# A change to a kernel

A Trainium2 kernel in Tile. Each change is traced through the code before it is run; then its result is given, and at the end why.

## The inputs

From the reference program:

~~~python
D_MODEL = 1024
BATCH = 1
SEQ = 512
DEPTH = 1
HEAD_DIM = 64
RET_HEADS = 8
DSA_HEADS = 8
RET_WIDTH = RET_HEADS * HEAD_DIM
DSA_WIDTH = DSA_HEADS * HEAD_DIM
MIX_WIDTH = RET_WIDTH + DSA_WIDTH
IDX_HEADS = 8
IDX_DIM = 64
TOPK_MAX = 256
RET_CHUNK = 128
Q_BLOCK = 128
D_FF = 2816
CONV_WIDTH = 3
ROPE_THETA = 10000.0
EPS = 1e-6
IN_SIZES = (RET_WIDTH, RET_WIDTH, RET_WIDTH, RET_WIDTH,
            DSA_WIDTH, HEAD_DIM, HEAD_DIM,
            IDX_HEADS * IDX_DIM, IDX_DIM, IDX_HEADS)
IN_WIDTH = 4 * RET_WIDTH + DSA_WIDTH + 2 * HEAD_DIM + IDX_HEADS * IDX_DIM + IDX_DIM + IDX_HEADS
DEPTH_2 = 2
N_A_LAYERS = DEPTH_2 // 2
N_B_LAYERS = DEPTH_2 - N_A_LAYERS
HGRN_EXPAND = 128
HGRN_HEADS = D_MODEL // HGRN_EXPAND
HGRN_DK = HGRN_EXPAND
HGRN_DV = D_MODEL // HGRN_HEADS
HGRN_D_KEY = HGRN_HEADS * HGRN_DK
HGRN_D_VAL = HGRN_HEADS * HGRN_DV
HGRN_CHUNK = 64
NSA_HEADS = 16
NSA_KV_HEADS = 4
NSA_GROUP = NSA_HEADS // NSA_KV_HEADS
N_BRANCH = 3
CMP_BLOCK = 32
def setup_inputs(seed=0):
    out = dict(first_inputs(seed))
    for name, value in second_inputs(seed + 1).items():
        if name != "x":
            out[name + "_2"] = value
    return out
def setup_inputs(seed=0):
    import zlib
    import numpy as np
    out = dict(_drawn_inputs(seed))
    spreads = {}
    factors = {'mix_norm_post': 3.308,
     'ffn_norm_pre': 3.174,
     'ffn_norm_post': 4.669,
     'conv_b': 6.691,
     'ada_b_2': 3.399,
     'norm_mix_2': 8.0,
     'norm_ffn_2': 8.0,
     'hgrn_out_norm_2': 8.0,
     'kv_ada_b_2': 8.0,
     'kv_norm_2': 27.059,
     'nsa_k_norm_2': 25.988,
     'cmp_pos_2': 30.129,
     'nsa_q_norm_2': 27.963}
    for name, (base, spread) in spreads.items():
        noise = np.random.default_rng([zlib.crc32(name.encode()), seed]).standard_normal(out[name].shape)
        drawn = base * np.exp(spread * noise) if base else spread * noise
        out[name] = __import__('jax').numpy.asarray(drawn.astype(out[name].dtype))
    for name, factor in factors.items():
        out[name] = (out[name] * factor).astype(out[name].dtype)
    return out
~~~

## The kernel

This version passes the check below. Parts that the changes do not touch are left out, as marked.

~~~python
from contextlib import ExitStack
import numpy as np
import concourse.bass as bass
import concourse.tile as tile
from concourse import mybir
from concourse._compat import with_exitstack
F32 = mybir.dt.float32
F32R = mybir.dt.float32r
BF16 = mybir.dt.bfloat16
U8 = mybir.dt.uint8
AF = mybir.ActivationFunctionType
ALU = mybir.AluOpType
AX = mybir.AxisListType
P = 128
S = 512
D = 1024
NT = S // P
KD = D // P
# ... lines 19 to 60 left out
def body(ctx: ExitStack, tc: tile.TileContext, A: dict, out: bass.AP, dbg=None, stop=None):
    nc = tc.nc
    PSUM = bass.MemoryType.PSUM
    V, SC, G, T = nc.vector, nc.scalar, nc.gpsimd, nc.tensor
# ... lines 65 to 68 left out
    def pool(stack, name, bufs=1, space=None, side="left"):
        kw = {"side": side, "reuse_waits": "tile"} if space is None else {"space": space}
        return stack.enter_context(tc.tile_pool(name=nm(name), bufs=bufs, **kw))
    def mk(p, shape, dt=F32, tag=None, bufs=None):
        tag = tag or nm("t")
        kw = {} if bufs is None else {"bufs": bufs}
        return p.tile(list(shape), dt, tag=tag, name=nm(tag), **kw)
    def dump(name, aps):
        if dbg is not None and name in dbg:
            for i, a in enumerate(aps):
                nc.sync.dma_start(dbg[name][i], a)
    cp = pool(ctx, "const")
    wp = pool(ctx, "weights")
    stAda = ExitStack()
    ap_ = pool(stAda, "ada", side="right")
    sp = pool(ctx, "small")
    ps_state = {}
    def psum(**sizes):
# ... lines 87 to 90 left out
        ps_state["pools"] = {
            n: st.enter_context(tc.tile_pool(name=nm("ps" + n), bufs=b, space=PSUM, reuse_waits="tile"))
            for n, b in sizes.items()}
        assert sum(sizes.values()) <= 8
    def bank(tag="bank"):
        return mk(ps_state["pools"][tag], [P, 512], tag=tag)
# ... lines 97 to 102 left out
    x0 = [mk(xpl, [P, D]) for _ in range(NT)]
    ident = mk(cp, [P, P])
    nc.sync.dma_start(ident, A["ident"])
# ... lines 106 to 108 left out
    V.tensor_copy(identb, ident)
# ... lines 110 to 120 left out
    at = {}
    def addrows(name, ap):
        at[name] = sum(r.shape[0] for r in rows)
        rows.append(ap.rearrange("(r p) -> r p", p=P))
# ... lines 125 to 142 left out
    def load_rows(g):
# ... lines 144 to 149 left out
            a, b = max(pos, g * P), min(pos + n, (g + 1) * P)
            if a < b:
                nc.sync.dma_start(rt[a - g * P:b - g * P, :], r[a - pos:b - pos, :])
            pos += n
        b = bank()
        T.transpose(b[:, :P], rt, ident)
        V.tensor_copy(cols[:, g * P:(g + 1) * P], b[:, :P])
    def col(name, k=0, n=1):
# ... lines 158 to 163 stand in the diff
            raw = mk(wp, [P, WN], tag="wraw", bufs=3)
            o = 0
            r3 = raw[:, :kk * n].rearrange("p (k n) -> p k n", n=n)
            for v in views:
# ... lines 168 to 175 stand in the diff
                lo[:, :kk * n].rearrange("p (k n) -> p k n", n=n))
    last_lo = [None]
    PRIO = 600
    n_inst = [-200]
    def dense_T(act, w, cranges, evac, tag="acc"):
        n = sum(c1 - c0 for c0, c1 in cranges)
        K = len(act)
        if n > 256:
            accs = [bank(tag)[:, :n] for _ in range(NT)]
        else:
            two = [bank(tag) for _ in range(2)]
            accs = [two[t // 2][:, (t % 2) * 256:(t % 2) * 256 + n] for t in range(NT)]
        step = max(1, WN // n)
        for kp in range(0, K, step):
            kk = min(step, K - kp)
            hi, lo = load_w([w[kp * P:(kp + kk) * P, c0:c1] for c0, c1 in cranges], kk, n)
            for t in range(NT):
                ts_ = slice(t * P, (t + 1) * P)
                for j in range(kk):
                    ah, al = act[kp + j]
                    first, last = kp + j == 0, kp + j == K - 1
                    odd = n <= 256 and t % 2 == 1
                    T.matmul(accs[t], ah[:, ts_], hi[:, j, :], start=first and not odd, stop=False, skip_group_check=odd)
                    T.matmul(accs[t], ah[:, ts_], lo[:, j, :], start=False, stop=False, skip_group_check=odd)
                    T.matmul(accs[t], al[:, ts_], hi[:, j, :], start=False, stop=last, skip_group_check=odd)
# ... lines 201 to 208 stand in the diff
        K = len(act)
        npc = -(-K // 8)
        step = -(-K // npc)
        for kp in range(0, K, step):
            kk = min(step, K - kp)
            yield (kp, kk) + load_w([w[kp * P:(kp + kk) * P, c0:c0 + n]], kk, n)
    def dense_F(act, w, c0, n=P, tag="acc", split=False):
        a = bank(tag)[:n]
        if split:
            pieces = list(pieces_F(act, w, c0, n))
            for h in HALVES:
                for piece in pieces:
                    dense_piece(act, piece, (a[:, h], h, h.start == 0))
        else:
            for piece in pieces_F(act, w, c0, n):
                dense_piece(act, piece, (a, slice(0, S), True))
                fill()
        return a
    def dense_halves(act, w, chunks, evac, tag="acc"):
        pieces = {c: list(pieces_F(act, w, c * P, P)) for c in chunks}
        for n, h in enumerate(HALVES):
            for c in chunks:
                a = bank(tag)[:, :HALF]
# ... lines 232 to 234 left out
    def dense_piece(act, piece, part):
        K = len(act)
        kp, kk, hi, lo = piece
        a, h, own = part
        for j in range(kk):
# ... lines 240 to 242 left out
            T.matmul(a, hi[:, j, :], ah, start=k == 0 and own, stop=False, skip_group_check=not own)
            T.matmul(a, hi[:, j, :], al, start=False, stop=False, skip_group_check=not own)
            T.matmul(a, lo[:, j, :], ah, start=False, stop=k == K - 1, skip_group_check=not own)
# ... lines 246 to 248 left out
    def fill():
        for _ in range(rate[0]):
# ... lines 251 to 256 left out
    def ada_block(w, c0, done):
        box = {}
# ... lines 259 to 275 left out
    def ada_mod(key, w, bias, gain, nw):
        c = mk(cp, [P, nw, KD], tag=key + "c")
        def colblock(which, half):
            def done(a):
# ... lines 280 to 283 left out
                dst = c[:, which, o:o + 4]
# ... lines 285 to 298 left out
    def rsq(dst, ss, n, width, parts=P):
        V.tensor_scalar(dst, ss, 1.0 / width, EPS, op0=ALU.mult, op1=ALU.add)
        G.tensor_tensor(dst, dst, mhalf[:parts, :n], ALU.pow)
    def new_act(stack, side="right"):
        fp = pool(stack, "act", side=side)
        hi = mk(fp, [P, KD, S], F32R, tag="acthi")
        lo = mk(fp, [P, KD, S], F32R, tag="actlo")
        return [(hi[:, k, :], lo[:, k, :]) for k in range(KD)], hi, lo
    class Stats:
        def __init__(self, pl):
            self.pl, self.acc, self.b, self.n = pl, None, [None, None], [0, 0]
        def add(self, src):
            sq = mk(self.pl, [P, S], tag="sq", bufs=2)
            SC.activation(sq, src, AF.Square)
            if self.acc is None:
                self.acc = sq
            else:
                new = mk(self.pl, [P, S], tag="sqa", bufs=2)
                G.tensor_tensor(new, self.acc, sq, ALU.add)
                self.acc = new
        def total(self, h, src, last):
            if self.b[h] is None:
                self.b[h] = bank()
            b = self.b[h]
            for t in range(2):
                T.matmul(b[:, HALF + t:HALF + t + 1], src[:, t * P:(t + 1) * P], ones,
                         start=self.n[h] == 0 and t == 0, stop=last, skip_group_check=True)
            self.n[h] += 1
        def part(self, h, src, last):
            sq = mk(self.pl, [P, HALF], tag="sqh", bufs=4)
            SC.activation(sq, src, AF.Square)
            if self.n[h] == 0 and self.acc is not None:
                self.total(h, self.acc[:, HALVES[h]], False)
            self.total(h, sq, last)
        def rstd(self, h):
            b = self.b[h]
            r = mk(sp, [P, 2], tag="rstd", bufs=2)
            rsq(r, b[:, HALF:HALF + 2], 2, D)
            for t in range(2):
                T.matmul(b[:, t * P:(t + 1) * P], r[:, t:t + 1].to_broadcast([P, P]), ident, start=True, stop=True)
            return b[:, :HALF]
    def norm_act(act, pl, h, rs, scale, shift=None):
        hs = HALVES[h]
        for k in range(KD):
            hi, lo = act[k][0][:, hs], act[k][1][:, hs]
            y = mk(pl, [P, HALF], tag="ymod", bufs=4)
            V.scalar_tensor_tensor(y, xF[:, k, hs], scale(k), rs, op0=ALU.mult, op1=ALU.mult)
            pool_lo = k % 2 == 1
            if shift is not None and pool_lo:
                y2 = mk(pl, [P, HALF], tag="ymod", bufs=4)
                SC.activation(y2, y, AF.Identity, bias=shift(k))
                y = y2
            if shift is None or pool_lo:
                SC.copy(hi, y)
                (G if pool_lo else V).tensor_tensor(lo, y, hi, ALU.subtract)
            else:
                SC.activation(hi, y, AF.Identity, bias=shift(k))
                V.scalar_tensor_tensor(lo, y, shift(k), hi, op0=ALU.add, op1=ALU.subtract)
    def mod_act(act, pl, h, rs, key):
        m = have[key]
        norm_act(act, pl, h, rs, lambda k: m[:, 1, k:k + 1], lambda k: m[:, 0, k:k + 1])
# ... lines 360 to 365 stand in the diff
            T.transpose(b[:, k * P:(k + 1) * P], src[:, k * P:(k + 1) * P], ident)
        sl = (slice(None), slice(k0, k0 + n), slice(t * P, (t + 1) * P))
        split_ps(hi[sl], lo[sl], b[:, :n * P].rearrange("p (k n) -> p k n", k=n))
    def rope(dst, src, tab, tmp, H):
        c = tab[:, 0:1, :].to_broadcast([P, H, 64])
        V.tensor_tensor(dst, src, c, ALU.mult)
        for a, b in ((0, 32), (32, 0)):
            s = tab[:, 1:2, a:a + 32].to_broadcast([P, H, 32])
            V.tensor_tensor(tmp[:, :, a:a + 32], src[:, :, b:b + 32], s, ALU.mult)
        G.tensor_tensor(dst, dst, tmp, ALU.add)
    def stack_q(pl, src, tag, bufs=2):
        b = bank()
        for p in range(2):
            T.transpose(b[:, p * P:(p + 1) * P], src[:, p * P:(p + 1) * P], ident)
        q = mk(pl, [P, 4, P], F32R, tag=tag, bufs=bufs)
        q4 = q.rearrange("p (pr two) t -> p pr two t", two=2)
        b3 = b[:, :2 * P].rearrange("p (pr t) -> p pr t", pr=2)
        for par in range(2):
            ps = b3[par * 64:par * 64 + 64]
# ... lines 385 to 392 stand in the diff
            if 0 <= step + 6 < n and len(units[step + 6]) > 4:
                units[step + 6][4]()
            for k in range(3):
                u = step - LAG[k]
                if 0 <= u < n and units[u][k] is not None:
                    units[u][k]()
# ... lines 399 to 408 stand in the diff
            T.matmul(l[:, :n], q[:, h, :], kh[:, :n], start=True, stop=False)
            T.matmul(l[:, :n], q[:, h, :], kl[:, :n], start=False, stop=False)
            if mask is None:
# ... lines 412 to 437 stand in the diff
            T.transpose(b[:, t * P:(t + 1) * P], srcs(t), ident)
        kh = mk(pl, [P, S], F32R, tag=tag + "h")
        kl = mk(pl, [P, S], F32R, tag=tag + "l")
        split_ps(kh, kl, b)
        return kh, kl
    def bc(ap, H, n, parts=P):
        return ap.unsqueeze(2).to_broadcast([parts, H, n])
    def heads(ap, d=64):
        return ap.rearrange("p (h d) -> p h d", d=d)
    stP, stO = ExitStack(), ExitStack()
    with ExitStack() as st:
        pl = pool(st, "norm")
        r = mk(sp, [P, 4], tag="rstd", bufs=2)
        ss = mk(sp, [P, 4], tag="ss0")
        for t in range(NT):
            jk = mk(pl, [P, D], tag="jk", bufs=2)
            SC.activation(jk, x0[t], AF.Square, accum_out=ss[:, t:t + 1])
        rsq(r, ss, 4, D)
        for k in range(KD):
            b = bank("acc")
            for t in range(NT):
                T.transpose(b[:, t * P:(t + 1) * P], x0[t][:, k * P:(k + 1) * P], ident)
            (SC.copy if k % 2 else V.tensor_copy)(xF[:, k, :], b)
        load_rows(0)
        act, hi, lo = new_act(stP)
        for h in range(2):
            b = bank()
            for t in range(2):
                T.matmul(b[:, t * P:(t + 1) * P], r[:, 2 * h + t:2 * h + t + 1].to_broadcast([P, P]), ident,
                         start=True, stop=True)
            norm_act(act, pl, h, b[:, :HALF], lambda k: col("mix_pre", k))
    stX.close()
    w_in = A["w_in"][0]
# ... lines 471 to 477 stand in the diff
        nc.sync.dma_start(ret, A["ret"])
        bd = mk(mp, [P, P])
        nc.sync.dma_start(bd, A["bd"])
        def roped(t, ps, r, H):
            tm = mk(tp, [P, 512], tag="rt", bufs=1)
            rope(heads(r), heads(ps), rope1[:, t], heads(tm[:, :H * 64]), H)
        def to_F(t, r, dsts):
            b = bank()
            n = r.shape[-1] // P
            for p in range(n):
                T.transpose(b[:, p * P:(p + 1) * P], r[:, p * P:(p + 1) * P], ident)
            for j, d in enumerate(dsts):
                SC.copy(d[:, :, t * P:(t + 1) * P],
# ... lines 491 to 504 stand in the diff
            load_rows(g)
        with tc.issue_after(last_lo[0].ins):
            V.tensor_copy(csil, col("c", 0, KD))
        SC.activation(csil, csil, AF.Silu)
        akh, akl = stack_k(mp, lambda t: ak2[t].rearrange("p a d -> p (a d)"), "ak")
        ikF = mk(mp, [P, S])
        b = bank()
        for t in range(NT):
            T.transpose(b[:, t * P:(t + 1) * P], ik2[t].rearrange("p a d -> p (a d)"), ident)
        SC.copy(ikF, b)
        iqF = [mk(mp, [P, 2, S], tag="F4", bufs=4) for _ in range(2)]
        def ev_iq(t, ps):
            r = mk(tp, [P, 512], tag="rr", bufs=2)
# ... lines 518 to 520 left out
        def ev_aq(t, ps):
            roped(t, ps, aqr[t], 8)
            G.tensor_scalar(aqr[t], aqr[t], 0.125, 0.0, op0=ALU.mult, op1=ALU.add)
        masks = [trib]
        def index_tile(i):
            n = (i + 1) * P
            sc = mk(tp, [P, S], tag="isc", bufs=1)
            for h in range(8):
                l = bank()
                pr, par = divmod(h, 2)
                hs = slice(par * 64, par * 64 + 64)
                T.matmul(l[:, :n], iqF[pr // 2][hs, pr % 2, i * P:(i + 1) * P], ikF[hs, :n], start=True, stop=True)
                rl = mk(tp, [P, S], tag="rel", bufs=2)
                SC.activation(rl[:, :n], l[:, :n], AF.Relu)
                w = iw[i][:, h:h + 1]
                if h == 0:
                    G.tensor_scalar(sc[:, :n], rl[:, :n], w, 0.0, op0=ALU.mult, op1=ALU.add)
                else:
                    V.scalar_tensor_tensor(sc[:, :n], rl[:, :n], w, sc[:, :n], op0=ALU.mult, op1=ALU.add)
            V.tensor_tensor(sc[:, n - P:n], sc[:, n - P:n], tri, ALU.add)
            for r in range(16):
                m8 = mk(sp, [P, 8], tag="m8", bufs=2)
                V.max(m8, sc[:, :n])
                V.match_replace(sc[:, :n], m8, sc[:, :n], GONE)
            mb = mk(mp, [P, S], BF16)
            V.tensor_scalar(mb[:, :n], sc[:, :n], -2e38, NEG, op0=ALU.is_gt, op1=ALU.mult)
            masks.append(mb)
        def sparse_tile(i):
            units = []
            for g in range(2):
# ... lines 551 to 575 stand in the diff
            rqF = mk(mp, [P, 2, S], tag="F4", bufs=4)
            rkF = mk(mp, [P, 2, S], tag="F4", bufs=4)
            kz = [mk(mp, [P, 256], tag=f"kz{t}", bufs=1) for t in range(NT - 1)]
            rv = [mk(mp, [P, 256], tag=f"rv{t}", bufs=1) for t in range(NT)]
            def ev_qk(t, ps):
                r = mk(tp, [P, 512], tag="rr", bufs=2)
                roped(t, ps, r, 8)
                to_F(t, r, [rqF, rkF])
                if t < NT - 1:
                    G.tensor_tensor(heads(kz[t]), heads(r[:, 256:512]), bc(ret[:, 4 * hf:4 * hf + 4], 4, 64), ALU.mult)
            dense_T(act, w_in, [(c0, c0 + 256), (512 + c0, 512 + c0 + 256)], ev_qk)
            def ev_vg(t, ps):
                SC.copy(rv[t], ps[:, 0:256])
                SC.activation(mix[t][:, c0:c0 + 256], ps[:, 256:512], AF.Silu)
            dense_T(act, w_in, [(1024 + c0, 1024 + c0 + 256), (1536 + c0, 1536 + c0 + 256)], ev_vg)
            return rqF, rkF, kz, rv
        def retain(hf, rqF, rkF, kz, rv):
            c0 = hf * 256
            R = mk(mp, [P, 2, P], tag="R", bufs=2)
            for c in range(NT):
                cs = slice(c * P, (c + 1) * P)
                sT = mk(tp, [P, 4, P], tag="sT", bufs=1)
                for par in range(2):
                    hs = slice(par * 64, par * 64 + 64)
                    b = bank()
                    b3 = b[:, :2 * P].rearrange("p (h n) -> p h n", h=2)
                    for pr in range(2):
                        T.matmul(b3[:, pr, :], rkF[hs, pr, cs], rqF[hs, pr, cs], start=True, stop=True)
                    V.tensor_tensor(sT.rearrange("p (pr two) n -> p pr two n", two=2)[:, :, par, :], b3,
                                    dec[:, 4 * hf:4 * hf + 4, :].rearrange("p (pr two) n -> p pr two n", two=2)[:, :, par, :],
                                    ALU.mult)
                po = bank()
                for h in range(4):
                    T.matmul(po[:, h * 64:(h + 1) * 64], sT[:, h, :], rv[c][:, h * 64:(h + 1) * 64],
                             start=True, stop=True)
                o = mk(tp, [P, 256], tag="ro", bufs=2)
                if c > 0:
                    for p in range(2):
                        T.matmul(po[:, 256 + p * P:256 + (p + 1) * P], rqF[:, p, cs], R[:, p, :], start=True, stop=True)
                    V.tensor_tensor(heads(o), heads(po[:, 256:512]), bc(ret[:, 8 + 4 * hf:12 + 4 * hf], 4, 64), ALU.mult)
                    V.tensor_tensor(o, po[:, 0:256], o, ALU.add)
                else:
                    SC.copy(o, po[:, 0:256])
                if c < NT - 1:
                    pS = bank()
# ... lines 621 to 624 left out
                    bd3 = bd.unsqueeze(1).to_broadcast([P, 2, P])
                    if c == 0:
                        V.tensor_tensor(R, pS3, bd3, ALU.mult)
                    else:
                        sm_ = mk(tp, [P, 2, P], tag="rsm", bufs=1)
                        V.tensor_tensor(sm_, pS3, bd3, ALU.mult)
                        G.tensor_tensor(R, R, bc(ret[:, 16 + 2 * hf:18 + 2 * hf], 2, P), ALU.mult)
                        V.tensor_tensor(R, R, sm_, ALU.add)
                sq = mk(tp, [P, 512], tag="rt", bufs=1)
                SC.activation(sq[:, :256], o, AF.Square)
                ss = mk(sp, [P, 16], tag="ss16", bufs=4)
                V.tensor_reduce(ss[:, 0:4], heads(sq[:, :256]), axis=AX.X, op=ALU.add)
                rsq(ss[:, 8:12], ss[:, 0:4], 4, 64)
                V.tensor_tensor(heads(o), heads(o), bc(ss[:, 8:12], 4, 64), ALU.mult)
                G.tensor_tensor(mix[c][:, c0:c0 + 256], mix[c][:, c0:c0 + 256], o, ALU.mult)
        dense_T(act, w_in, [(2048, 2560)], ev_aq)
        index_tile(1)
        sparse_tile(0)
        index_tile(2)
        sparse_tile(1)
        p0 = project(0)
        retain(0, *p0)
        index_tile(3)
        sparse_tile(2)
        p1 = project(1)
# ... lines 650 to 660 stand in the diff
        return
    def branch(act, w, pl, gain, tail):
        f = mk(pl, [P, KD, S])
        st_f = Stats(pl)
        for c in range(KD - tail):
            ps = dense_F(act, w, c * P)
            SC.copy(f[:, c, :], ps)
            st_f.add(ps)
        out = []
        def evac(h, hs, c, ps):
            SC.copy(f[:, c, hs], ps)
            st_f.part(h, ps, c == KD - 1)
            if c < KD - 1:
# ... lines 674 to 676 left out
            for c in range(KD):
                V.scalar_tensor_tensor(f[:, c, hs], f[:, c, hs], col(gain, c), rs, op0=ALU.mult, op1=ALU.mult)
                e = V if c % 2 else G
                e.tensor_tensor(xF[:, c, hs], xF[:, c, hs], f[:, c, hs], ALU.add)
                stx.part(h, xF[:, c, hs], c == KD - 1)
            out.append(stx.rstd(h))
        dense_halves(act, w, range(KD - tail, KD), evac)
        return out
    stF, stA = ExitStack(), ExitStack()
    act2, hi, lo = new_act(stA, "left")
    pl = pool(stF, "wout")
    rs = branch(act, A["w_out"][0], pl, "mix_post", 4)
    stO.close()
# ... lines 690 to 693 left out
    dumpF = lambda name: dump(name, [xF[:, :, t * P:(t + 1) * P] for t in range(NT)])
# ... lines 695 to 700 left out
    def hidden(pl, s, hid):
        hi = mk(pl, [P, S], F32R)
        lo = mk(pl, [P, S], F32R)
        split_ps(hi, lo, s)
        hid.append((hi, lo))
    stF = ExitStack()
    pl = pool(stF, "ffn", side="right")
    w_up = A["w_up"][0]
    hid = []
    for j in range(NFF):
        rate[0] = int(j >= 4)
        ys = []
        for c in (j, j + NFF):
            ps = dense_F(act, w_up, c * P, split=j < 2)
            y = mk(pl, [P, S], tag="cy", bufs=4)
            SC.activation(y, ps, AF.Identity, scale=col("conv_w2", c), bias=col("conv_b", c))
# ... lines 717 to 730 left out
    act, hi, lo = new_act(stP)
# ... lines 732 to 754 left out
        pl = pool(stF, "ffn", side="right")
# ... lines 756 to 768 left out
    stO = ExitStack()
    with ExitStack() as st:
# ... lines 771 to 795 left out
        def gates2(fr, qr):
# ... lines 797 to 799 left out
            pr = mk(ht, [P, W2], tag="hp", bufs=1)
# ... lines 801 to 807 left out
        def levels2(fr, k, q, e, pr, ins):
# ... lines 809 to 816 left out
            for x in range(2):
                b = bank()
                b3 = b.rearrange("p (c n) -> p c n", c=4)
                for c in range(NT):
                    cs = slice(x * S + c * P, x * S + (c + 1) * P)
# ... lines 822 to 825 left out
            for n in range(9):
                m = 1 << n
                nb = W2 // (2 * m)
# ... lines 829 to 843 left out
                for x in range(2):
                    b = bank()
                    ax = a[:, x * S:(x + 1) * S]
                    if n < 7:
                        b3 = b.rearrange("p (c n) -> p c n", c=4)
                        for c in range(NT):
                            cs = slice(c * P, (c + 1) * P)
# ... lines 851 to 868 left out
        def values2(p, aD, a1, a2):
            for x in range(2):
                po = bank()
                hs = slice((2 * p + x) * P, (2 * p + x + 1) * P)
# ... lines 873 to 895 left out
        def gate(cb, g, ins):
            with after(ins):
                sg = []
                for r in g:
                    s_ = mk(ht, [P, W2], tag="hk" if r is g[0] else "he", bufs=1)
# ... lines 901 to 912 left out
        fr, qr = project2(0, True)
        for p in range(4):
# ... lines 915 to 920 left out
            if p < 3:
                fr, qr = project2(p + 1)
            if p == 2:
                g0 = gate_in(0)
            if p == 3:
                g1 = gate_in(1)
                stP.close()
                act, hi, lo = new_act(stO)
# ... lines 929 to 933 left out
    def mixer_out(act, stO, w, key, nxt):
        stF, stA = ExitStack(), ExitStack()
        act2, hi, lo = new_act(stA, "left")
        pl = pool(stF, "mout")
# ... lines 938 to 961 left out
    act, hi, lo = new_act(stK)
    for h in range(2):
        SC.copy(rsS[:, HALVES[h]], rs[h])
# ... lines 965 to 971 left out
    with ExitStack() as st:
        kp_ = pool(st, "nsakv")
        gq = mk(kp_, [P, 64])
        nc.sync.dma_start(gq, A["nsa_q_norm_2"][0].partition_broadcast(P))
        V.tensor_scalar(gq, gq, 0.125, None, op0=ALU.mult)
        gk = []
        for j in range(3):
            gk.append(mk(kp_, [P, 64]))
            nc.sync.dma_start(gk[j], A["nsa_k_norm_2"][j].partition_broadcast(P))
        cmpm = mk(kp_, [P, NT, 32])
        nc.sync.dma_start(cmpm, A["cmpm"])
        cmpb = mk(kp_, [P, NT, 32], BF16)
        V.tensor_scalar(cmpb, cmpm, 1.0, 1e30, op0=ALU.subtract, op1=ALU.mult)
        rope2 = mk(kp_, [P, NT, 2, 64])
        nc.sync.dma_start(rope2, A["rope2"])
        kst = {}
        vsel = {}
        stQ, stO = ExitStack(), ExitStack()
        def head_norm(ps, H, dst, gain, tmp):
            n = ps.shape[0]
            SC.activation(tmp, ps, AF.Square)
            ss = mk(sp, [P, 16], tag="ss16", bufs=4)
            V.tensor_reduce(ss[:n, 0:H], heads(tmp), axis=AX.X, op=ALU.add)
            rsq(ss[:n, 8:8 + H], ss[:n, 0:H], H, 64, n)
            V.tensor_tensor(dst, heads(ps), bc(ss[:n, 8:8 + H], H, 64, n), ALU.mult)
            G.tensor_tensor(dst, dst, gain[:n].unsqueeze(1).to_broadcast([n, H, 64]), ALU.mult)
        with ExitStack() as st2:
            qn = pool(st2, "qnorm")
            stT = ExitStack()
            tp = pool(stT, "kvtmp")
            psum(acc=4, bank=2, cmp=2)
            w = A["nsa_w_kv_2"]
            pos = mk(tp, [32, 2, 2, 64])
            for j in range(2):
                for dup in range(2):
                    nc.sync.dma_start(pos[:, j, dup, :], A["cmp_pos_2"][j])
            posT = mk(tp, [P, 2, 32])
            b = bank()
            for j in range(2):
                T.transpose(b[:, j * 32:(j + 1) * 32], pos[:, j].rearrange("p a d -> p (a d)"), ident[:32, :32])
# ... lines 1012 to 1019 stand in the diff
                blocks.append(x2)
                G.memset(x2[64:128, :, S - 16:], 0.0)
                for pr in range(2):
                    ps = dense_F(act, w, j * 256 + pr * P)
                    for par in range(2):
                        h = 2 * pr + par
                        src = ps[par * 64:par * 64 + 64, :]
                        V.tensor_tensor(x2[0:64, h, :].rearrange("p (c r) -> p c r", r=16),
                                        src.rearrange("p (c r) -> p c r", r=16),
                                        posT[0:64, j, 0:16].unsqueeze(1).to_broadcast([64, 32, 16]), ALU.add)
                        V.tensor_tensor(x2[64:128, h, 0:S - 16].rearrange("p (c r) -> p c r", r=16),
                                        src[:, 16:].rearrange("p (c r) -> p c r", r=16),
# ... lines 1032 to 1040 stand in the diff
                    rope(k2[t][:, :, 0, :], heads(kn), rope2[:, t], heads(tm), 4)
                    SC.copy(k2[t][:, :, 1, :], k2[t][:, :, 0, :])
                dense_T(act, w, [(c0, c0 + 512)], ev_kv)
                for h in range(4):
                    kst[name, h] = stack_k(kp_, lambda t: k2[t][:, h].rearrange("p a d -> p (a d)"), f"{name}{h}")
            for j, x2 in enumerate(blocks):
                w1 = A["cmp_w1_2"][j].rearrange("(half r d) n -> half d r n", half=2, d=64)
# ... lines 1048 to 1054 stand in the diff
                        for mc in range(2):
                            T.matmul(pc[mc][:, :124].rearrange("p (h c) -> p h c", h=4),
                                     w1t[:, r, mc * P:(mc + 1) * P], x2v[:, :, 0:31, r0 + r],
                                     start=r0 + r == 0, stop=r0 + r == 15)
                w2 = mk(tp, [P, 2, 64], tag="w2c")
                nc.sync.dma_start(w2, A["cmp_w2_2"][j].rearrange("(k p) n -> p k n", p=P))
                hidc = mk(tp, [P, 2, 124], tag="hidc")
                for mc in range(2):
                    SC.activation(hidc[:, mc, :], pc[mc][:, :124], AF.Silu)
                b = bank()
                if j == 0:
                    for mc in range(2):
                        T.matmul(b[:124, :64], hidc[:, mc, :], w2[:, mc, :], start=mc == 0, stop=mc == 1)
                    kc2 = mk(tp, [124, 2, 64])
                    tm = mk(tp, [P, 256], tag="ktm", bufs=2)
                    head_norm(b[:124, :64], 1, kc2[:, 0:1, :], gk[0], tm[:124, :64])
                    V.tensor_copy(kc2[:, 1, :], kc2[:, 0, :])
                    b2 = bank()
                    T.transpose(b2[:, :124], kc2.rearrange("p a d -> p (a d)"), ident[:124, :124])
                    split_ps(kch[:, :, :31], kcl[:, :, :31], b2[:, :124].rearrange("p (h c) -> p h c", h=4))
                    zz = mk(tp, [P, 4])
                    V.memset(zz, 0.0)
                    V.tensor_copy(kch[:, :, 31], zz)
                    V.tensor_copy(kcl[:, :, 31], zz)
                else:
                    for g in range(4):
# ... lines 1081 to 1095 stand in the diff
        wq = A["nsa_w_q_2"][0]
        ps = dense_F(act, wq, D, 48)
        sg = mk(tq, [48, S], tag="p", bufs=4)
        SC.activation(sg, ps, AF.Sigmoid)
        b = bank()
        for t in range(NT):
            T.transpose(b[:, t * 48:(t + 1) * 48], sg[:, t * P:(t + 1) * P], ident[:48, :48])
        V.tensor_copy(gts.rearrange("p t n -> p (t n)"), b[:, :NT * 48])
        units = []
        qpl = {}
        def query(g):
            qpl[g] = [mk(qp, [P, 256], tag=f"qpl{t}", bufs=2) for t in range(NT)]
            def ev_q(t, ps):
                tm = mk(tq, [P, 256], tag="qtm", bufs=2)
                head_norm(ps, 4, heads(qpl[g][t]), gq, tm)
# ... lines 1111 to 1116 stand in the diff
            def pre():
                qro = mk(tq, [P, 256], tag="qro", bufs=2)
                tm = mk(tq, [P, 256], tag="qtm", bufs=2)
                rope(heads(qro), heads(qpl[g][i]), rope2[:, i], heads(tm), 4)
                box["qp"] = stack_q(tq, qpl[g][i], "qs", 4)
                box["qr"] = stack_q(tq, qro, "qs", 4)
            def cmp_scores():
                qs = box["qp"]
                l = bank("l")
                l3 = l[:, :P].rearrange("p (h c) -> p h c", h=4)
                for h in range(4):
                    T.matmul(l3[:, h, :], qs[:, h, :], kch[:, g, :], start=True, stop=False)
                    T.matmul(l3[:, h, :], qs[:, h, :], kcl[:, g, :], start=False, stop=False)
                    T.matmul(l3[:, h, :], identb, cmpb[:, i, :], start=False, stop=True)
                box["ms"] = ms = mk(sp, [P, 16], tag="ms", bufs=2)
                V.tensor_reduce(ms[:, 0:4], l3, axis=AX.X, op=ALU.max)
                box["pcm"] = pcm = mk(tq, [P, 4, 32], tag="pcm", bufs=2)
                V.tensor_tensor(pcm, l3, bc(ms[:, 0:4], 4, 32), ALU.subtract)
                SC.activation(pcm, pcm, AF.Exp)
                V.tensor_tensor(pcm, pcm, cmpm[:, i:i + 1, :].to_broadcast([P, 4, 32]), ALU.mult)
                V.tensor_reduce(ms[:, 4:8], pcm, axis=AX.X, op=ALU.add)
# ... lines 1138 to 1181 stand in the diff
            for i in range(NT):
                us = nsa_units(g, i)
                if g < 3 and i == 2:
                    f0 = us[0][0]
# ... lines 1186 to 1196 stand in the diff
    dumpF("x3")
    if stop == "x3":
        stA.close()
        return
    stF = ExitStack()
    hid = swiglu(1, act, stA, stF)
    op = pool(stF, "out")
    gate = have["m3"]
    for c in range(KD):
        ps = dense_F(hid, A["ffn_w_out_2"][1], c * P)
        V.scalar_tensor_tensor(xF[:, c, :], ps, gate[:, 2, c:c + 1], xF[:, c, :], op0=ALU.mult, op1=ALU.add)
        b = bank()
        for t in range(NT):
            T.transpose(b[:, t * P:(t + 1) * P], xF[:, c, t * P:(t + 1) * P], ident)
        o = mk(op, [P, S], tag="out", bufs=2)
        SC.copy(o, b)
# ... lines 1213 to 1220 left out
def kernel(**inputs):
# ... lines 1222 to 1230 left out
    out = nc.dram_tensor("out_0_dram", (1, S, D), F32, kind="ExternalOutput").ap()
# ... lines 1232 to 1235 left out
~~~

## The check

Each version is built for the chip and then run in the instruction-level simulator with its race detector on. The run must end, and the outputs must be finite and agree with the reference within bounds. A version can fail by a data race, a semaphore race, a deadlock, NaN or inf, wrong values, a read of memory that it has not written, or a refusal by the build. The simulator fills memory that was never written with NaN and refuses most reads of bytes that still belong to an earlier tile. Tile gives a tile its slot at its first write; tiles of one tag take their slots in the order in which the code first writes them, while other ready work may be reordered; a deadlock over slots is found when the kernel is built.

## Change 1, to the kernel above

~~~diff
--- before.py
+++ after.py
@@ -158,6 +158,7 @@
         return cols[:, at[name] + k: at[name] + k + n]
     csil = mk(cp, [P, KD])
     WN = 1024
+    WB = 4
     def load_w(views, kk, n):
         with tc.high_priority(min(PRIO, max(1, n_inst[0]))):
             n_inst[0] += 40
@@ -168,8 +169,8 @@
                 w = v.shape[-1]
                 nc.sync.dma_start(r3[:, :, o:o + w], v.rearrange("(k p) n -> p k n", p=P))
                 o += w
-            hi = mk(wp, [P, WN], F32R, tag="whi", bufs=4)
-            lo = mk(wp, [P, WN], F32R, tag="wlo", bufs=4)
+            hi = mk(wp, [P, WN], F32R, tag="whi", bufs=WB)
+            lo = mk(wp, [P, WN], F32R, tag="wlo", bufs=WB)
             SC.copy(hi[:, :kk * n], raw[:, :kk * n])
             last_lo[0] = V.tensor_tensor(lo[:, :kk * n], raw[:, :kk * n], hi[:, :kk * n], ALU.subtract)
         return (hi[:, :kk * n].rearrange("p (k n) -> p k n", n=n),
@@ -201,8 +202,6 @@
             fill()
         for t in range(NT):
             evac(t, accs[t])
-    HALF = S // 2
-    HALVES = (slice(0, HALF), slice(HALF, S))
     HALF = S // 2
     HALVES = (slice(0, HALF), slice(HALF, S))
     def pieces_F(act, w, c0, n):
@@ -360,6 +359,9 @@
     def split_ps(hi, lo, src):
         SC.copy(hi, src)
         V.tensor_tensor(lo, src, hi, ALU.subtract)
+    def split_sb(hi, lo, src):
+        SC.copy(hi, src)
+        G.tensor_tensor(lo, src, hi, ALU.subtract)
     def transposed_part(hi, lo, src, t, k0, n):
         b = bank()
         for k in range(n):
@@ -385,8 +387,7 @@
             SC.copy(q4[0:64, :, par, :], ps)
             V.tensor_tensor(q4[64:128, :, par, :], ps, q4[0:64, :, par, :], ALU.subtract)
         return q
-    flip = [0]
-    LAG = (0, 2, 4)
+    LAG = (0, 3, 5)
     def run_units(units):
         n = len(units)
         for step in range(-6, n + LAG[-1] + 1):
@@ -399,10 +400,11 @@
             u = step - LAG[2]
             if 0 <= u < n and len(units[u]) > 3 and units[u][3] is not None:
                 units[u][3]()
-    def head_unit(pl, i, qs, h, kk, val, mask, po, sm, nb):
+    def head_pair(pl, i, qs, pr, kk, val, mask, scale, po, first, last, nb):
         n = (i + 1) * P
         box = {}
-        def scores():
+        def scores(par):
+            h = 2 * pr + par
             kh, kl = kk()
             q = qs()
             l = bank("l" if "l" in ps_state["pools"] else "bank")
@@ -412,26 +414,41 @@
                 T.matmul(l[:, n - P:n], identb, trib, start=False, stop=True)
             else:
                 T.matmul(l[:, :n], identb, mask[:, :n], start=False, stop=True)
-            mx = mk(sp, [P, 1], tag="mx", bufs=8)
-            V.tensor_reduce(mx, l[:, :n], axis=AX.X, op=ALU.max, negate=True)
-            box["p"] = p = mk(pl, [P, S], tag="p", bufs=nb)
-            SC.activation(p[:, :n], l[:, :n], AF.Exp, bias=mx, accum_out=sm())
-        def turn():
-            p = box["p"]
+            mx = mk(sp, [P, 3], tag="mx", bufs=8)
+            V.tensor_reduce(mx[:, 0:1], l[:, :n], axis=AX.X, op=ALU.max, negate=True)
+            box[par] = p = mk(pl, [P, S], tag="p", bufs=nb)
+            SC.activation(p[:, :n], l[:, :n], AF.Exp, bias=mx[:, 0:1], accum_out=mx[:, 1:2])
+            V.reciprocal(mx[:, 2:3], mx[:, 1:2])
+            g = scale(h)
+            if g is None:
+                G.tensor_scalar(p[:, :n], p[:, :n], mx[:, 2:3], 0.0, op0=ALU.mult, op1=ALU.add)
+            else:
+                G.tensor_scalar(p[:, :n], p[:, :n], mx[:, 2:3], g, op0=ALU.mult, op1=ALU.mult)
+        def turn(par):
+            p = box[par]
             b = bank()
             for kt in range(i + 1):
                 T.transpose(b[:, kt * P:(kt + 1) * P], p[:, kt * P:(kt + 1) * P], ident)
-            box["pT"] = pT = mk(pl, [P, S], tag="pT", bufs=nb)
-            flip[0] ^= 1
-            if flip[0]:
-                SC.copy(pT[:, :n], b[:, :n])
-            else:
-                V.tensor_copy(pT[:, :n], b[:, :n])
+            if par == 0:
+                for c in ("whi", "wlo"):
+                    box[c] = mk(wp, [P, WN], F32R, tag=c, bufs=WB).rearrange("p (k h t) -> p k h t", h=2, t=P)
+            hi, lo = (box[c][:, :i + 1, par, :] for c in ("whi", "wlo"))
+            split_ps(hi, lo, b[:, :n].rearrange("p (k t) -> p k t", t=P))
         def values():
-            pT = box["pT"]
+            cs = slice(pr * 256, (pr + 1) * 256)
             for kt in range(i + 1):
-                T.matmul(po(), pT[:, kt * P:(kt + 1) * P], val(kt), start=kt == 0, stop=kt == i)
-        return [scores, turn, values]
+                for c in ("whi", "wlo"):
+                    T.matmul(po()[:, cs], val(kt), box[c][:, kt].rearrange("p h t -> p (h t)"),
+                             start=first and kt == 0 and c == "whi", stop=last and kt == i and c == "wlo",
+                             skip_group_check=pr == 1)
+        return [[lambda: scores(0), lambda: turn(0), None], [lambda: scores(1), lambda: turn(1), values]]
+    def put_heads(pl, dst, po):
+        p4 = po.rearrange("p (pr par t) -> p pr par t", pr=2, par=2)
+        s = mk(pl, [P, 2, P], tag="of", bufs=2)
+        for par in range(2):
+            here, there = slice(par * 64, par * 64 + 64), slice(64 - par * 64, 128 - par * 64)
+            SC.copy(s[here], p4[there, :, par, :])
+            V.tensor_tensor(dst[here], p4[here, :, par, :], s[here], ALU.add)
     def stack_k(pl, srcs, tag):
         b = bank()
         for t in range(NT):
@@ -471,7 +488,8 @@
     with ExitStack() as st:
         mp = pool(st, "mix")
         tp = pool(st, "mixtmp")
-        mix = [mk(mp, [P, D]) for _ in range(NT)]
+        mix = [mk(mp, [P, 512]) for _ in range(NT)]
+        oF = mk(mp, [P, 4, S])
         dec = mk(mp, [P, 8, P])
         nc.sync.dma_start(dec, A["dec"])
         ret = mk(mp, [P, 20])
@@ -491,14 +509,14 @@
                         b[:, j * 2 * P:(j + 1) * 2 * P].rearrange("p (k n) -> p k n", k=2))
         ak2 = [mk(mp, [P, 2, 64]) for _ in range(NT)]
         ik2 = [mk(mp, [P, 2, 64]) for _ in range(NT)]
-        av = [mk(mp, [P, 64]) for _ in range(NT)]
+        av = [mk(mp, [P, P], F32R) for _ in range(NT)]
         iw = [mk(mp, [P, 8]) for _ in range(NT)]
         aqr = [mk(mp, [P, 512]) for _ in range(NT)]
         def ev_small(t, ps):
             for src, dst in ((ps[:, 0:64], ak2[t]), (ps[:, 128:192], ik2[t])):
                 roped(t, src, dst[:, 0, :], 1)
                 G.tensor_copy(dst[:, 1, :], dst[:, 0, :])
-            SC.copy(av[t], ps[:, 64:128])
+            split_ps(av[t][:, 0:64], av[t][:, 64:128], ps[:, 64:128])
             SC.activation(iw[t], ps[:, 192:200], AF.Copy, scale=8.0 ** -0.5 * 64.0 ** -0.5)
         dense_T(act, w_in, [(2560, 2688), (3200, 3272)], ev_small)
         for g in range(1, ngrp):
@@ -551,25 +569,15 @@
                 box = {}
                 def pre(g=g, box=box):
                     box["qs"] = stack_q(tp, aqr[i][:, g * 256:(g + 1) * 256], "qs")
-                def po(h, box=box):
+                def po(box=box):
                     if "po" not in box:
                         box["po"] = bank()
-                    return box["po"][:, h * 64:(h + 1) * 64]
-                def sm(h, box=box):
-                    if "sm" not in box:
-                        box["sm"] = mk(sp, [P, 8], tag="sm", bufs=6)
-                    return box["sm"][:, h:h + 1]
-                def end(g=g, box=box):
-                    s_ = box["sm"]
-                    V.reciprocal(s_[:, 4:8], s_[:, 0:4])
-                    V.tensor_tensor(heads(mix[i][:, 512 + g * 256:512 + (g + 1) * 256]), heads(box["po"][:, :256]),
-                                    bc(s_[:, 4:8], 4, 64), ALU.mult)
-                for h in range(4):
-                    u = head_unit(tp, i, lambda box=box: box["qs"], h, lambda: (akh, akl), lambda kt: av[kt], masks[i],
-                                  lambda h=h, po=po: po(h), lambda h=h, sm=sm: sm(h), 2)
-                    u += [end if h == 3 else None]
-                    u += [pre] if h == 0 else []
-                    units.append(u)
+                    return box["po"]
+                for pr in range(2):
+                    units += head_pair(tp, i, lambda box=box: box["qs"], pr, lambda: (akh, akl), lambda kt: av[kt],
+                                       masks[i], lambda h: None, po, pr == 0, True, 2)
+                units[-4] += [None, pre]
+                units[-1] += [lambda g=g, po=po: put_heads(tp, oF[:, 2 * g:2 * g + 2, i * P:(i + 1) * P], po())]
             run_units(units)
         def project(hf):
             c0 = hf * 256
@@ -650,11 +658,11 @@
         retain(1, *p1)
         sparse_tile(3)
         stP.close()
-        dump("mix", mix)
         act, hi, lo = new_act(stO)
-        for k0 in (0, 4):
-            for t in range(NT):
-                transposed_part(hi, lo, mix[t][:, k0 * P:(k0 + 4) * P], t, k0, 4)
+        for t in range(NT):
+            transposed_part(hi, lo, mix[t], t, 0, 4)
+        for k in range(4):
+            split_sb(hi[:, 4 + k], lo[:, 4 + k], oF[:, k])
     if stop == "mix":
         stO.close()
         stAda.close()
@@ -1012,8 +1020,10 @@
             V.tensor_copy(posT.rearrange("p j n -> p (j n)"), b[:, :64])
             kch = mk(kp_, [P, 4, 32], F32R)
             kcl = mk(kp_, [P, 4, 32], F32R)
-            vcbd = mk(kp_, [P, 4, 4, 64])
-            G.memset(vcbd, 0.0)
+            vc = mk(kp_, [32, 4, 2, 64], F32R)
+            vz = mk(tp, [32, 1])
+            G.memset(vz, 0.0)
+            SC.copy(vc.rearrange("p g a d -> p (g a d)"), vz.to_broadcast([32, 512]))
             blocks = []
             for j in range(2):
                 x2 = mk(tp, [P, 4, S])
@@ -1032,9 +1042,9 @@
                                         posT[64:128, j, 16:32].unsqueeze(1).to_broadcast([64, 31, 16]), ALU.add)
             for name, c0, gi in (("sel", 512, 1), ("win", 1024, 2)):
                 k2 = [mk(tp, [P, 4, 2, 64], tag=f"k2_{t}") for t in range(NT)]
-                vsel[name] = [mk(kp_, [P, 256]) for _ in range(NT)]
+                vsel[name] = [mk(kp_, [P, 4, 2, 64], F32R) for _ in range(NT)]
                 def ev_kv(t, ps):
-                    SC.copy(vsel[name][t], ps[:, 256:512])
+                    split_ps(vsel[name][t][:, :, 0, :], vsel[name][t][:, :, 1, :], heads(ps[:, 256:512]))
                     kn = mk(tp, [P, 256], tag="kn", bufs=2)
                     tm = mk(tp, [P, 256], tag="ktm", bufs=2)
                     head_norm(ps[:, 0:256], 4, heads(kn), gk[gi], tm)
@@ -1048,7 +1058,7 @@
                 pc = [bank("cmp") for _ in range(2)]
                 x2v = x2.rearrange("p h (c r) -> p h c r", r=16)
                 for r0 in range(0, 16, 4):
-                    w1t = mk(tp, [P, 4, 256], tag="w1t", bufs=5)
+                    w1t = mk(tp, [P, 4, 256], tag="w1t", bufs=4)
                     for half in range(2):
                         nc.sync.dma_start(w1t[half * 64:half * 64 + 64], w1[half, :, r0:r0 + 4, :])
                     for r in range(4):
@@ -1081,15 +1091,15 @@
                         for mc in range(2):
                             T.matmul(b[:31, g * 64:(g + 1) * 64], hidc[:, mc, g * 31:(g + 1) * 31], w2[:, mc, :],
                                      start=mc == 0, stop=mc == 1)
-                    for h in range(4):
-                        V.tensor_copy(vcbd[32 * h:32 * h + 31, :, h, :], heads(b[:31, :256]))
+                    split_ps(vc[:31, :, 0, :], vc[:31, :, 1, :], heads(b[:31, :256]))
             stT.close()
             stK.close()
             act, hi, lo = new_act(stQ)
             for h in range(2):
                 mod_act(act, qn, h, rsS[:, HALVES[h]], "m2")
         qp = pool(st, "nsaq")
-        otile = [mk(qp, [P, D]) for _ in range(NT)]
+        oF = mk(qp, [P, KD, S])
+        out_act = {}
         gts = mk(qp, [P, NT, 48])
         tq = pool(st, "nsatmp")
         psum(acc=2, l=2, bank=2, po=2)
@@ -1111,6 +1121,15 @@
             dense_T(act, wq, [(g * 256, g * 256 + 256)], ev_q)
             if g == 3:
                 stQ.close()
+                out_act["act"] = new_act(stO)
+                for gg in done:
+                    split_group(gg)
+                done.clear()
+        done = []
+        def split_group(g):
+            _, hi, lo = out_act["act"]
+            for k in (2 * g, 2 * g + 1):
+                split_sb(hi[:, k], lo[:, k], oF[:, k])
         def nsa_units(g, i):
             gs_ = slice(g * 256, (g + 1) * 256)
             box = {}
@@ -1138,44 +1157,42 @@
                 V.tensor_scalar(ms[:, 4:8], ms[:, 4:8], 1e-30, None, op0=ALU.max)
                 V.reciprocal(ms[:, 8:12], ms[:, 4:8])
                 V.tensor_tensor(ms[:, 8:12], ms[:, 8:12], gts[:, i, 4 * g:4 * g + 4], ALU.mult)
+                G.tensor_tensor(pcm, pcm, bc(ms[:, 8:12], 4, 32), ALU.mult)
             def cmp_turn():
                 b = bank()
-                T.transpose(b[:, :P], box["pcm"].rearrange("p h c -> p (h c)"), ident)
-                box["pcT"] = pcT = mk(tq, [P, P], tag="pcT", bufs=3)
-                SC.copy(pcT, b[:, :P])
+                for h in range(4):
+                    T.transpose(b[:32, h * P:(h + 1) * P], box["pcm"][:, h, :], ident)
+                box["pcT"] = [mk(wp, [P, WN], F32R, tag=c, bufs=WB)[:32, :S] for c in ("whi", "wlo")]
+                split_ps(*box["pcT"], b[:32])
             def cmp_values():
-                b = bank()
-                T.matmul(b[:, :256], box["pcT"], vcbd[:, g].rearrange("p h d -> p (h d)"), start=True, stop=True)
-                V.tensor_tensor(heads(otile[i][:, gs_]), heads(b[:, :256]), bc(box["ms"][:, 8:12], 4, 64), ALU.mult)
-            def po(n):
+                for x in box["pcT"]:
+                    T.matmul(po(), vc[:, g].rearrange("p a d -> p (a d)"), x,
+                             start=False, stop=False, skip_group_check=True)
+            def po():
                 if "po" not in box:
                     box["po"] = bank("po")
-                return box["po"][:, n * 64:(n + 1) * 64]
-            def sm(n):
-                if "sm" not in box:
-                    box["sm"] = mk(sp, [P, 16], tag="sm16", bufs=3)
-                return box["sm"][:, n:n + 1]
+                return box["po"]
             def end():
-                s_ = box["sm"]
-                V.reciprocal(s_[:, 8:16], s_[:, 0:8])
-                s2 = s_[:, 8:16].rearrange("p (b h) -> p b h", b=2)
-                V.tensor_tensor(s2, s2, gts[:, i, 16:48].rearrange("p (b h) -> p b h", b=2)[:, :, 4 * g:4 * g + 4], ALU.mult)
-                oc = mk(tq, [P, 8, 64], tag="oc", bufs=1)
-                V.tensor_tensor(oc, heads(box["po"]), bc(s_[:, 8:16], 8, 64), ALU.mult)
-                for br in range(2):
-                    G.tensor_tensor(otile[i][:, gs_], otile[i][:, gs_],
-                                    oc[:, 4 * br:4 * br + 4, :].rearrange("p h d -> p (h d)"), ALU.add)
+                ts_ = slice(i * P, (i + 1) * P)
+                put_heads(tq, oF[:, 2 * g:2 * g + 2, ts_], po())
+                if g == 3:
+                    _, hi, lo = out_act["act"]
+                    split_sb(hi[:, 6:8, ts_], lo[:, 6:8, ts_], oF[:, 6:8, ts_])
+                elif i == NT - 1:
+                    if "act" in out_act:
+                        split_group(g)
+                    else:
+                        done.append(g)
             us = []
             for br, name in enumerate(("sel", "win")):
-                for h in range(4):
-                    n = br * 4 + h
-                    u = head_unit(tq, i, lambda: box["qr"], h, lambda name=name: kst[name, g],
-                                  lambda kt, name=name: vsel[name][kt][:, g * 64:(g + 1) * 64], None,
-                                  lambda n=n: po(n), lambda n=n: sm(n), 4)
-                    u += [end if n == 7 else None]
-                    us.append(u)
+                for pr in range(2):
+                    us += head_pair(tq, i, lambda: box["qr"], pr, lambda name=name: kst[name, g],
+                                    lambda kt, name=name: vsel[name][kt][:, g].rearrange("p a d -> p (a d)"), None,
+                                    lambda h, br=br: gts[:, i, 16 * (br + 1) + 4 * g + h:16 * (br + 1) + 4 * g + h + 1],
+                                    po, br == 0 and pr == 0, br == 1, 4)
+            us[-1] += [end]
+            us[0] += [None, pre]
             us.insert(2, [cmp_scores, cmp_turn, cmp_values])
-            us[0].append(pre)
             return us
         query(0)
         for g in range(4):
@@ -1186,11 +1203,7 @@
                     us[0][0] = lambda f0=f0, g=g: (query(g + 1), f0())
                 units += us
         run_units(units)
-        dump("nsa", otile)
-        act, hi, lo = new_act(stO)
-        for g in range(4):
-            for t in range(NT):
-                transposed_part(hi, lo, otile[t][:, g * 256:(g + 1) * 256], t, 2 * g, 2)
+        act = out_act["act"][0]
     psum(acc=4, bank=4)
     stN.close()
     act, stA = mixer_out(act, stO, A["nsa_w_out_2"][0], "m2", "m3")
~~~

### Trace

1. The hunks, in order.
   - `WB = 4` names the depth of tags `whi`/`wlo`; a duplicate `HALF`/`HALVES` goes.
   - `split_sb` is added: ScalarE copy, GpSimd subtract.
   - `LAG` goes from (0,2,4) to (0,3,5).
   - `head_unit` becomes `head_pair`: normalised `p`, transposes split into `whi`/`wlo`, values with V stationary, `po` a whole bank.
   - `put_heads` is added, tag `of`, 2 bufs.
   - Mix: `mix` narrows to 512 columns, `oF` [P,4,512] appears, `av` becomes a hi/lo pair, the sparse units are rebuilt and the final split changes.
   - NSA: `vcbd` becomes `vc`, `vsel` becomes hi/lo, `w1t` drops to 4 bufs, `otile` becomes `oF`. `new_act(stO)` moves into `query(3)`, and the cmp branch and `end` are rewritten.

2. Layout of a pair. `box[c]` is [P,1024] viewed as k=4, h=2, t=128, and `turn(par)` writes [:, :i+1, par, :]. At i=0 this is one 128-column block per head, at i=3 four, filling all 1024 columns. `values` reads kt ≤ i only, as [P,256]. Every byte read was written by turn(0) or turn(1), and `values` sits on the second unit, after both.

3. Does the output land in the right head? Stationary `av[kt]` holds hi in columns 0:64 and lo in 64:128, so PSUM rows 0:64 carry v_hi·p and rows 64:128 carry v_lo·p. Columns are pr·256+par·128+t. `put_heads` adds the two halves into partition par·64+d, block pr, which is feature (2pr+par)·64+d. That is the order the transposed `mix` had. The add has one PSUM input and one SBUF input starting in the same quadrant, and ScalarE does the half shift, so each operand is legal.

4. Accumulation bits in `po`. In sparse, pr=0 starts with `start=True`; the Trainium skill's PSUM page says that clears the bits of the whole 2 KiB bank in the written quadrants. Pair pr=1 then issues `start=False` onto clear bits, overwrites at its first matmul and adds afterwards. Could pr=1 come before pr=0? Values run in unit order and share one tile, so dependencies keep them ordered. In NSA the order is sel pr0 (unit 1), cmp (unit 2), sel pr1 (4), win pr0 (6), win pr1 (8). Cmp covers 512 columns with `start=False`: it adds on 0:256 and overwrites on 256:512. Sel pr1 passes `first` false and adds. No later start clears a sum.

5. Compressed branch. Is row 31 of `vc` written? `SC.copy(vc..., vz.to_broadcast([32, 512]))` writes all 32 rows before the split fills :31. Transposes put head h at b[:32, h·128:], matching `po` columns h·128+t. The matmul is K=32, M=128, N=512, within a bank. Gates enter `pcm` through `ms[:, 8:12]`, written just above; the gates of the other branches use 16(br+1)+4g+h, equal to the old (b h) slice.

6. Unit lists. `units[-4] += [None, pre]` gives length 5 with index 3 None, which `units[u][3] is not None` skips; `pre` is at index 4. `us[-1] += [end]` puts `end` at index 3, after its own values. The None in slot 2 is tested by the runner. `us.insert(2, ...)` leaves us[0] first. These indices hold.

7. Slots of `whi`/`wlo`: can 4 run out? A pair takes a slot at step u+3 and is released by values at u+6. Pairs arrive every 2 units, so two overlap, three with cmp. The hard place is `query(g+1)`, run inside scores at unit 0 of block i=2. Already turned and not yet valued there are pairs (-6,-5) and (-4,-3): two slots. `dense_T` with n=256 and K=8 takes step 4, thus two pieces: at most 2+2=4. The next pair writes at step 1, after pair (-6,-5) was valued at step 0. It fits.

8. `p` in sparse has 2 bufs while turn now lags 3. Scores(2) needs p(0)'s slot, freed by turn(0) at step 3, later in code. Is that a cycle through tag `bank`? First writes run l0, l1, l2, l3, t0, l4, t1, l5, t2, l6, t3, po, l7, t4. Exp 2 waits for t0, so l2 and l3 are held while t0 takes a third bank; t0 needs only p(0), already made. Later l6, l7 and po are held and t4 takes the fourth; it frees p(4), then exp 6 and l6. t3 drains into `whi`, which has room. In this order four banks are therefore held at once.
   The mix phase's `psum` call is left out. `dense_T` with n=512 takes four `acc`, and the total is capped at 8, so four is the most `bank` can have; the printed lines do not show fewer. The cycle closes given four.

9. The NSA phase has nb=4: p(u+4) is written after turn(u) at step u+3. `l` has its own two banks. `qs` has 4 bufs, two per block; `pre` of the next block comes at step 3 of the current one, when the older block's scores are all out. `po` of one block ends before the next begins, with two banks there.

10. The early `new_act(stO)`. It follows `stQ.close()` after query(3)'s matmuls, with equal size on the same side. `done` is filled by ends of g=0 and g=1: group 1's last end runs 5 steps after its last unit, while query(3) comes 19 steps after it. Group 2 finds `act` and calls `split_group(2)` at i=3; group 3 splits per tile over blocks 6:8. All eight blocks are written before `mixer_out`. `done` is bound before the first call in the run.

11. GpSimd operands: `p`, `mx`, `gts`, `pcm`, `ms`, `vz`, `oF` and the `hi` and `lo` of `split_sb` are all SBUF; the Trainium skill's PSUM page bars GpSimd from PSUM, and `split_sb` never receives a bank. Both pointer scalars are fp32. F32R tiles feeding matmuls are written by engine copies and subtracts, with `vc` zeroed by a copy.

12. Space. Mix: `mix`+`oF` stay at 16 KiB, `av` adds 1 KiB, `pT` gives back 4, `of` takes 2. NSA: kept tiles grow by 8−4+2=6 KiB, `w1t` gives 4 back in the first part, and `pT`, `oc`, `pcT` exceed that growth in the second. The first part grows about 2 KiB; its total cannot be formed here.

13. Forecast: no fault is certain. The riskiest access is the p/bank chain of step 8, closed by turn(0) needing only p(0) and a free bank; next is the four-slot count of step 7. A slot deadlock or a space refusal remains possible behind unseen lines, but a pass is expected.

Verdict before the run: it passes the check (chance of passing: 74 in 100).

### Result

The version passed the check.

## Why change 1 passed

A near version failed with a data race:

~~~text
PsumBankConflict: PSUM bank conflict (core 0): PE WRITE(po_2556_13228) and the earlier PE WRITE(po_2556_13228) both use PSUM bank 6, partitions 0-31, and nothing orders them: the earlier instruction is PE instruction #7345 and engine PE is only synchronized with PE instructions through #7338. PSUM collision: two Tensor Engine matmuls from different row tiles (stationary operands at SBUF partitions 0 and 32, tiling mode 32x128) write the same PSUM bank quadrant (partitions 0-127 and 0-127) without ordering. The PE array runs different row tiles of one tiling mode concurrently; on trn2 this is NRT error 1004 (PSUM_COLLISION) at 4 or more fp32 columns per matmul and silently wrong sums at 1-2 c [cut]
~~~

From that version to this one:

~~~diff
--- before.py
+++ after.py
@@ -1021,8 +1021,8 @@
             kch = mk(kp_, [P, 4, 32], F32R)
             kcl = mk(kp_, [P, 4, 32], F32R)
-            vc = mk(kp_, [P, 4, 2, 64], F32R)
-            vz = mk(tp, [P, 1])
+            vc = mk(kp_, [32, 4, 2, 64], F32R)
+            vz = mk(tp, [32, 1])
             G.memset(vz, 0.0)
-            SC.copy(vc.rearrange("p g a d -> p (g a d)"), vz.to_broadcast([P, 512]))
+            SC.copy(vc.rearrange("p g a d -> p (g a d)"), vz.to_broadcast([32, 512]))
             blocks = []
             for j in range(2):
@@ -1092,7 +1092,5 @@
                             T.matmul(b[:31, g * 64:(g + 1) * 64], hidc[:, mc, g * 31:(g + 1) * 31], w2[:, mc, :],
                                      start=mc == 0, stop=mc == 1)
-                    for h in range(4):
-                        d = vc[32 * h:32 * h + 31]
-                        split_ps(d[:, :, 0, :], d[:, :, 1, :], heads(b[:31, :256]))
+                    split_ps(vc[:31, :, 0, :], vc[:31, :, 1, :], heads(b[:31, :256]))
             stT.close()
             stK.close()
@@ -1163,13 +1161,12 @@
             def cmp_turn():
                 b = bank()
-                T.transpose(b[:, :P], box["pcm"].rearrange("p h c -> p (h c)"), ident)
-                box["pcT"] = pcT = mk(tq, [P, 2, P], F32R, tag="pcT", bufs=2)
-                split_ps(pcT[:, 0], pcT[:, 1], b[:, :P])
+                for h in range(4):
+                    T.transpose(b[:32, h * P:(h + 1) * P], box["pcm"][:, h, :], ident)
+                box["pcT"] = [mk(wp, [P, WN], F32R, tag=c, bufs=WB)[:32, :S] for c in ("whi", "wlo")]
+                split_ps(*box["pcT"], b[:32])
             def cmp_values():
-                for h in range(4):
-                    hs = slice(32 * h, 32 * h + 32)
-                    for c in range(2):
-                        T.matmul(po()[:, h * P:(h + 1) * P], vc[hs, g].rearrange("p a d -> p (a d)"),
-                                 box["pcT"][hs, c, :], start=False, stop=False, skip_group_check=True)
+                for x in box["pcT"]:
+                    T.matmul(po(), vc[:, g].rearrange("p a d -> p (a d)"), x,
+                             start=False, stop=False, skip_group_check=True)
             def po():
                 if "po" not in box:
~~~

The place where it could most easily have broken is the compressed branch, whose products go into the bank `po` that sel and win also accumulate in. Here `vc` is `[32, 4, 2, 64]` and `pcT` is cut `[:32, :S]`, so both operands of each `cmp_values` matmul start at partition 0. Each of the two matmuls covers all 512 columns. Every write of `po` then comes from row position 0, and matmuls there finish in program order.

The near version kept one copy of V per head at partitions 32h and issued, per head, `vc[hs, g]` against `box["pcT"][hs, c, :]` with `hs = slice(32 * h, 32 * h + 32)`. The message names this: stationary operands at SBUF partitions 0 and 32, tiling mode 32x128, both writing `po` in bank 6 with nothing ordering them. Disjoint columns did not help.

The rule is in the message and in the Trainium skill's PSUM page: different row tiles may not write one bank × quadrant at the same time, and software must order them. The new `cmp_turn` makes the single row tile possible, by transposing each head separately to `b[:32, h * P:(h + 1) * P]`.

On a chip. No chip run of this version is shown, and a pass in the simulator leaves that open.

The trace in hindsight. Step 5 came nearest: "The matmul is K=32, M=128, N=512, within a bank" has the shapes, but did not ask which row tile the matmul uses. Step 4's bit account holds, but the trace never raised the row-tile collision that the near version met.

Step 10's count holds when "it" in "query(3) comes 19 steps after it" is read as group 1's last unit. A block has 9 units; group 1's last end is 5 steps after its last unit, and query(3) runs at group 2's block 2, whose first unit is 19 units after that last unit, so 14 steps after the end. The order stands.

Step 8 leaned on a left-out bank size and step 7 on a slot count; the pass settles that no slot deadlock arose, and step 12's space doubt.

To carry over. When several matmuls accumulate into one PSUM bank, check the start partition of each stationary operand: different row tiles of one tiling mode that write the same bank quadrant without ordering collide even on disjoint columns.
